# A change to a kernel

A Trainium2 kernel in raw Bass. Each change is traced through the code before it is run; then its result is given, and at the end why.

## The inputs

From the reference program:

~~~python
D_MODEL = 1024
BATCH = 1
SEQ = 512
DEPTH = 1
DEC_BATCH = 1
DEC_SEQ = 64
PAST_LEN = 512
CHUNK = 64
HEAD_DIM = 64
SWA_HEADS = 8
SWA_KV_HEADS = 2
SWA_GROUP = SWA_HEADS // SWA_KV_HEADS
WINDOW = 128
WINDOW_CHUNKS = WINDOW // CHUNK
SB_HEADS = 8
SB_BLOCK = 128
N_BUCKETS = 32
MAX_DISTANCE = 128
D_FF = 4 * D_MODEL
EPS = 1e-6
NEG_INF = -1e30
SWA_Q = SWA_HEADS * HEAD_DIM
SWA_KV = SWA_KV_HEADS * HEAD_DIM
SB_W = SB_HEADS * HEAD_DIM
D_IN = SWA_Q + 2 * SWA_KV + 3 * SB_W + 2 * D_MODEL
SPLITS = (SWA_Q, SWA_Q + SWA_KV, SWA_Q + 2 * SWA_KV, SWA_Q + 2 * SWA_KV + SB_W,
          SWA_Q + 2 * SWA_KV + 2 * SB_W, SWA_Q + 2 * SWA_KV + 3 * SB_W)
kernel_name = "streaming_swa_sink_stickbreak_hybrid_step"
_drawn_inputs = setup_inputs
def setup_inputs(seed: int = 0) -> dict:
    key = jax.random.key(seed)
    ks = jax.random.split(key, 20)
    f = jnp.float32
    def nrm(k, shape, scale):
        return jax.random.normal(k, shape, f) * scale
    swa_cache = min(WINDOW, PAST_LEN)
    return {
        "x_prompt": nrm(ks[0], (BATCH, SEQ, D_MODEL), 1.0),
        "x_sample": nrm(ks[1], (DEC_BATCH, DEC_SEQ, D_MODEL), 1.0),
        "cache_swa_k": nrm(ks[2], (DEPTH, DEC_BATCH, swa_cache, SWA_KV_HEADS, HEAD_DIM), 1.0),
        "cache_swa_v": nrm(ks[3], (DEPTH, DEC_BATCH, swa_cache, SWA_KV_HEADS, HEAD_DIM), 1.0),
        "cache_sb_k": nrm(ks[4], (DEPTH, DEC_BATCH, PAST_LEN, SB_HEADS, HEAD_DIM), 1.0),
        "cache_sb_v": nrm(ks[5], (DEPTH, DEC_BATCH, PAST_LEN, SB_HEADS, HEAD_DIM), 1.0),
        "rel_bias_table": nrm(ks[6], (N_BUCKETS, SWA_HEADS), 0.1),
        "g_norm1": 1.0 + nrm(ks[7], (DEPTH, D_MODEL), 0.05),
        "w_in": nrm(ks[8], (DEPTH, D_MODEL, D_IN), D_MODEL ** -0.5),
        "swa_sinks": nrm(ks[9], (DEPTH, SWA_HEADS), 0.5),
        "w_proj_a": nrm(ks[10], (DEPTH, SWA_Q, D_MODEL), SWA_Q ** -0.5),
        "w_proj_b": nrm(ks[11], (DEPTH, SB_W, D_MODEL), SB_W ** -0.5),
        "w_out": nrm(ks[12], (DEPTH, D_MODEL, D_MODEL), D_MODEL ** -0.5),
        "g_norm2": 1.0 + nrm(ks[13], (DEPTH, D_MODEL), 0.05),
        "w_up": nrm(ks[14], (DEPTH, D_MODEL, D_FF), D_MODEL ** -0.5),
        "w_down": nrm(ks[15], (DEPTH, D_FF, D_MODEL), D_FF ** -0.5),
        "g_final": 1.0 + nrm(ks[16], (D_MODEL,), 0.05),
    }
def setup_inputs(seed=0):
    import zlib
    import numpy as np
    out = dict(_drawn_inputs(seed))
    spreads = {}
    factors = {'cache_sb_k': 2.857, 'rel_bias_table': 8.0, 'swa_sinks': 8.0}
    for name, (base, spread) in spreads.items():
        noise = np.random.default_rng([zlib.crc32(name.encode()), seed]).standard_normal(out[name].shape)
        drawn = base * np.exp(spread * noise) if base else spread * noise
        out[name] = __import__('jax').numpy.asarray(drawn.astype(out[name].dtype))
    for name, factor in factors.items():
        out[name] = (out[name] * factor).astype(out[name].dtype)
    return out
~~~

## The kernel

This version passes the check below. Parts that the changes do not touch are left out, as marked.

~~~python
from contextlib import ExitStack
import numpy as np
import concourse.bass as bass
from concourse import mybir
F32 = mybir.dt.float32
F32R = mybir.dt.float32r
BF16 = mybir.dt.bfloat16
I32 = mybir.dt.int32
ALU = mybir.AluOpType
ACT = mybir.ActivationFunctionType
P = 128
D = 1024
KT = D // P
SEQ, NEW = 512, 64
TOK = SEQ + NEW
HALF = TOK // 2
TT = SEQ // P
PAST, WIN, CH = 512, 128, 64
HD, SBH, SWH, KVH = 64, 8, 8, 2
# ... lines 20 to 25 left out
QA, KA, VA, QB, KB, VB = 0, 4, 5, 6, 10, 14
# ... lines 27 to 31 left out
def width(t):
    return P if t < TT else NEW
def build(nc, x_prompt, x_sample, cache_swa_k, cache_swa_v, cache_sb_k, cache_sb_v, rel_table, g1, w_in, sinks,
          w_pa, w_pb, w_out, g2, w_up, w_down, gf, consts, onehot, y_prompt, y_sample, p_swa_k, p_swa_v,
          p_sb_k, p_sb_v, s_swa_k, s_swa_v, s_sb_k, s_sb_v):
    with ExitStack() as ctx:
        def sem(name):
            return ctx.enter_context(nc.semaphore(name))
# ... lines 40 to 48 left out
        w_hi = keep("w_hi", [P, 4, KT, P], F32R)
        w_lo = keep("w_lo", [P, 4, KT, P], F32R)
        raw = keep("raw", [P, 2, KT, 2 * P])
        a_hi = keep("a_hi", [P, KT, TOK], F32R)
        a_lo = keep("a_lo", [P, KT, TOK], F32R)
        xoff = top[0]
        xT = keep("xT", [P, KT, TOK])
        rms = keep("rms", [P, TOK])
        ident = keep("ident", [P, P])
# ... lines 58 to 60 left out
        mask2 = keep("mask2", [P, 2 * P], BF16)
        smask = keep("smask", [P, 4 * NEW], BF16)
        gcol = keep("gcol", [P, 2 * KT])
# ... lines 64 to 66 left out
        ss = keep("ss", [P, 8])
# ... lines 68 to 75 left out
        def work(name, shape, off, dt=F32):
            return at(name, shape, dt, wk + off)
        qkvT = work("qkvT", [P, QKV, TOK], 0)
        sp_hi = work("sp_hi", [P, SBW], 32256, F32R)
        sp_lo = work("sp_lo", [P, SBW], 37888, F32R)
        oa_hi = work("oa_hi", [P, 4, TOK], 43520, F32R)
        oa_lo = work("oa_lo", [P, 4, TOK], 43520 + 9216, F32R)
        gate = work("gate", [P, KT, TOK], 43520)
        m_a = work("m_a", [P, KT, TOK], 61952)
        ob_hi = work("ob_hi", [P, 4, TOK], 80384, F32R)
        ob_lo = work("ob_lo", [P, 4, TOK], 80384 + 9216, F32R)
# ... lines 87 to 94 left out
        qa_st = at("qa_st", [P, 2, 4, TOK], F32R, xoff)
# ... lines 96 to 103 left out
        va_st = work("va_st", [P, 6, KVH, 2, HD], 91648, F32R)
        vaR = work("vaR", [P, 3, P], 97792)
        kaR = work("kaR", [P, 2, P], 99328)
        ckaR = work("ckaR", [P, P], 100352)
        frow = work("frow", [SWH, RELS], 94976)
        oneh = work("oneh", [NB, RELS], 97024)
# ... lines 110 to 115 stand in the diff
        mg = work("mg", [P, 2, 2, TOK], 0)
        h_hi = work("h_hi", [P, KT, TOK], 0, F32R)
        h_lo = work("h_lo", [P, KT, TOK], 18432, F32R)
        sq_sum = work("sq_sum", [P, TOK], 36864)
        sq = work("sq", [P, 2, TOK], 39168)
        up_t = work("up_t", [P, 2, TOK], 43776)
        up_f = work("up_f", [P, 2, TOK], 48384)
        x_out = work("x_out", [P, TT + 1, D], 52992)
        gf_b = work("gf_b", [P, D], 73472)
        rrep2 = work("rrep2", [P, TT + 1, P], 77568)
        pan = ctx.enter_context(nc.psum_tensor("pan", [P, 2, 2, 512], F32))
        att = ctx.enter_context(nc.psum_tensor("att", [P, 4, 512], F32))
        x_spill = nc.dram_tensor("x_spill", [P, KT, TOK], F32, kind="Internal").ap()
        rel_rows = nc.dram_tensor("rel_rows", [SWH, RELS], F32, kind="Internal").ap()
        toep = nc.dram_tensor("toep", [P, SWH, RELS], F32, kind="Internal").ap()
        raw_in = [sem("raw_in0"), sem("raw_in1")]
# ... lines 132 to 138 stand in the diff
        xT_out, xT_ready, h_hi_ready, h_ready = sem("xT_out"), sem("xT_ready"), sem("h_hi_ready"), sem("h_ready")
        ss_ready, ss_out, mean_ready, root_ready, rtok_ready = sem("ss_ready"), sem("ss_out"), sem("mean_ready"), sem("root_ready"), sem("rtok_ready")
        rrep_ready, rms_out, rms_ready = sem("rrep_ready"), sem("rms_out"), sem("rms_ready")
        spilled = sem("spilled")
        frow_out, frow_ready, rows_out, toep_out, bias_in = sem("frow_out"), sem("frow_ready"), sem("rows_out"), sem("toep_out"), sem("bias_in")
        ca_in = sem("ca_in")
        va_out, va_hi = sem("va_out"), sem("va_hi")
        sw_staged, sc_out, max_ready = sem("sw_staged"), sem("sc_out"), sem("max_ready")
        negm_ready, snk_ready, exp_ready, den_ready, rden_ready = sem("negm_ready"), sem("snk_ready"), sem("exp_ready"), sem("den_ready"), sem("rden_ready")
        qa_hi_ready, ka_hi_ready, pT_split = sem("qa_hi_ready"), sem("ka_hi_ready"), sem("pT_split")
        p_ready, pT_out, pT_ready, swo_out, swo_hi, swo_taken = sem("p_ready"), sem("pT_out"), sem("pT_ready"), sem("swo_out"), sem("swo_hi"), sem("swo_taken")
        krows_out, vrows_out, vrows_ready, krows_ready = sem("krows_out"), sem("vrows_out"), sem("vrows_ready"), sem("krows_ready")
        csb_in, ckT_out, ckT_ready = sem("csb_in"), sem("ckT_out"), sem("ckT_ready")
        z_out, nabs_ready, e_ready, l_ready = sem("z_out"), sem("nabs_ready"), sem("e_ready"), sem("l_ready")
        sp_ready, sp_hi_ready, sp_split, tail_out, a_ready = sem("sp_ready"), sem("sp_hi_ready"), sem("sp_split"), sem("tail_out"), sem("a_ready")
        sbo_out, sbo_hi, sbo_taken = sem("sbo_out"), sem("sbo_hi"), sem("sbo_taken")
        kq_hi_ready, kq_ready, v_hi_ready, v_ready = sem("kq_hi_ready"), sem("kq_ready"), sem("v_hi_ready"), sem("v_ready")
        sp_added = sem("sp_added")
        a_hi_ready, a_split, ob_low, obt_ready = sem("a_hi_ready"), sem("a_split"), sem("ob_low"), sem("obt_ready")
        gate_ready, ma_gated = sem("gate_ready"), sem("ma_gated")
        mf_ready, m_hi_ready, m_ready = sem("mf_ready"), sem("m_hi_ready"), sem("m_ready")
        x_back = sem("x_back")
        sq_ready, sq_added, h2_hi_ready, h2_ready = sem("sq_ready"), sem("sq_added"), sem("h2_hi_ready"), sem("h2_ready")
        uf_ready, u_hi_ready, u_ready = sem("uf_ready"), sem("u_hi_ready"), sem("u_ready")
        xo_out, xo_ready, gf_in, y_ready_v, y_ready_a = sem("xo_out"), sem("xo_ready"), sem("gf_in"), sem("y_ready_v"), sem("y_ready_a")
        zero_ready, newton = sem("zero_ready"), sem("newton")
        stored = sem("stored")
        def sw_cols(t):
            return slice(0, WIN + NEW) if t == TT else slice(P, 2 * P) if t == 0 else slice(0, 2 * P)
# ... lines 168 to 170 left out
            return att[0:kn, 2, kb * 256:kb * 256 + 256].rearrange("p (e n) -> p e n", e=2)[:, :, 0:NEW]
        def proj_tile(n):
            return 4 * (n // 4) + 2 * (n % 2) + (n // 2) % 2
        def halves(ap):
            return ap.rearrange("p (h t) -> p h t", h=2)
        def pan_out(buf):
# ... lines 177 to 182 stand in the diff
            return (j + 2) % 4
        BANK = {"A": 0, "B": 512, "C": 1024}
        PROMPT_W = {"A": 512, "B": 512, "C": 384}
        SAMPLE_W = {"A": 512, "B": 512, "C": 256}
        PROMPT_KB = {0: (0, 0, 0, 512), 1: (2, 1024, 128, 384), 2: (1, 512, 256, 256), 3: (1, 768, 256, 256)}
        SAMPLE_KB = {0: (0, 0), 1: (0, 256), 2: (1, 512), 3: (1, 768), 4: (2, 1024)}
# ... lines 189 to 192 left out
        V_BANKS = (att[:, 3], pan[:, 1, 0], pan[:, 1, 1], att[:, 3], att[:, 3])
# ... lines 194 to 200 left out
        def _(sp_):
            def load(slot, d, view, free):
                if free is not None:
                    sp_.wait_ge(w_lo_ready, free)
                for h in range(2):
                    sp_.dma_start(raw[:, slot, 4 * h:4 * h + 4, :], view(h)).then_inc(raw_in[slot], 16)
            def wide(w, c):
                v = w.rearrange("(k p) n -> p k n", p=P)
                return lambda h: v[:, 4 * h:4 * h + 4, bass.ts(c, 256)]
# ... lines 210 to 232 stand in the diff
            sp_.dma_start(vaR[:, 1, :], cache_swa_v).then_inc(ca_in, 16)
            sp_.wait_ge(rows_out, 16)
# ... lines 235 to 241 stand in the diff
                load(0, None, wide(w_in, i * 2 + 4), i * 4 + 6)
            load(1, 9, proj(w_pa, 0), 16)
            load(0, 10, proj(w_pa, 1), 18)
            sp_.wait_ge(sw_staged, 1)
            for rows, prompt, sample in ((kaR[:, 0, :], p_swa_k, None), (vaR[:, 0, :], p_swa_v, None)):
                sp_.dma_start(prompt, rows).then_inc(stored, 16)
# ... lines 248 to 270 left out
            sp_.dma_start(xT[:], x_spill).then_inc(x_back, 16)
# ... lines 272 to 274 left out
            sp_.dma_start(gf_b[:], gf.unsqueeze(0).to_broadcast([P, D])).then_inc(gf_in, 16)
# ... lines 276 to 290 left out
        def _(pool):
            def split(slot, rs, j, ready):
                pool.wait_ge(w_hi_ready, ready)
                nc.gpsimd.tensor_tensor(w_lo[:, slot, :, :], raw[:, rs, :, j * P:(j + 1) * P],
                                        w_hi[:, slot, :, :].bitcast(F32), ALU.subtract).then_inc(w_lo_ready, 1)
# ... lines 296 to 300 left out
            def stage_low(i, q, done, count):
                pool.wait_ge(done, count)
                pool.wait_ge(kq_hi_ready, i * 2 + (q + 1))
                own, other = slice(q * HD, (q + 1) * HD), slice((1 - q) * HD, (2 - q) * HD)
                nc.gpsimd.tensor_tensor(q_lo[q][own], qkvT[own, i + QB, 0:SEQ], q_hi[q][own].bitcast(F32), ALU.subtract)
                nc.gpsimd.tensor_tensor(k_st[q][other], qkvT[own, i + KB, 0:SEQ], k_st[q][own].bitcast(F32), ALU.subtract)
                nc.gpsimd.tensor_tensor(q_lo[q][other], qkvT[own, i + QB, 0:SEQ], q_hi[q][own].bitcast(F32), ALU.subtract).then_inc(kq_ready, 1)
# ... lines 308 to 311 left out
            stage_low(0, 0, w_lo_ready, first_panel(5) + 3)
            split_body(5, (3,))
            stage_low(0, 1, w_lo_ready, first_panel(5) + 4)
            for q in range(2):
                split_body(6, (2 * q, 2 * q + 1))
                stage_low(1, q, w_lo_ready, first_panel(6) + 2 * q + 2)
            with pool.Fori(7, 9) as b:
                for j in range(4):
                    split_body(b, (j,))
                    pool.wait_ge(gate_ready, (b - 7) * 4 + j + 1)
                    nc.gpsimd.tensor_tensor(m_a[:, (b - 7) * 4 + j, :], m_a[:, (b - 7) * 4 + j, :],
                                            gate[:, (b - 7) * 4 + j, :], ALU.mult).then_inc(ma_gated, 1)
# ... lines 324 to 329 left out
        def _(act):
            def round_w(panel, j, loads):
                act.wait_ge(raw_in[1 - j // 2], loads * 32)
                act.wait_ge(tile_out, 2 * panel - 6)
                nc.scalar.activation(w_hi[:, slot4(j), :, :], raw[:, 1 - j // 2, :, (j % 2) * P:(j % 2 + 1) * P],
                                     ACT.Copy).then_inc(w_hi_ready, 1)
            def round_at(n):
                act.wait_ge(raw_in[n // 2 % 2], (n // 4 + 1) * 32)
                act.wait_ge(tile_out, 2 * n - 6)
                nc.scalar.activation(w_hi[:, n % 4, :, :], raw[:, n // 2 % 2, :, (n % 2) * P:(n % 2 + 1) * P], ACT.Copy).then_inc(w_hi_ready, 1)
# ... lines 340 to 369 stand in the diff
            act.wait_ge(frow_out, 1)
            nc.scalar.activation(frow[:], pan[0:SWH, 1, 0, 0:RELS], ACT.Copy).then_inc(frow_ready, 1)
            act.wait_ge(raw_in[1], 32)
            for j in range(2):
                nc.scalar.activation(w_hi[:, 2 + j, :, :], raw[:, 1, :, j * P:(j + 1) * P], ACT.Copy).then_inc(w_hi_ready, 1)
            for n in range(4, 11):
                round_at(n)
                if n == 5:
                    act.wait_ge(spilled, 16)
                    act.wait_ge(tile_taken, 2 * KA)
                    for e in range(2):
                        own = slice(e * HD, (e + 1) * HD)
                        nc.scalar.activation(qa_st[own, e], qkvT[own, QA:QA + 4, :], ACT.Copy).then_inc(qa_hi_ready, 1)
                if n == 8:
                    act.wait_ge(tile_taken, 2 * KA + 2)
                    for e in range(KVH):
                        own = slice(e * HD, (e + 1) * HD)
                        for half in (slice(0, HD), slice(HD, P)):
                            nc.scalar.activation(ka_hi[half, e, 0:SEQ], qkvT[own, KA, 0:SEQ], ACT.Copy)
                            last = nc.scalar.activation(ka_hi[half, e, SEQ + WIN:], qkvT[own, KA, SEQ:TOK], ACT.Copy)
                    last.then_inc(ka_hi_ready, 1)
            def exps(g):
                t, r = SW_ORDER[g % 5], g % 2
                w, ks = width(t), sw_cols(t)
                act.wait_ge(snk_ready, g + 1)
                for e in range(2):
                    nc.scalar.activation(s_sw[0:w, r, e, ks], s_sw[0:w, r, e, ks], ACT.Exp, bias=negm[0:w, r, e:e + 1],
                                         accum_out=den[0:w, r, e:e + 1])
                nc.scalar.activation(snk[0:w, r, :], snk[0:w, r, :], ACT.Exp).then_inc(exp_ready, 1)
            def normalise(g):
                t, r = SW_ORDER[g % 5], g % 2
                w, ks = width(t), sw_cols(t)
                act.wait_ge(rden_ready, g + 1)
                for e in range(2):
                    last = nc.scalar.activation(s_sw[0:w, r, e, ks], s_sw[0:w, r, e, ks], ACT.Copy, scale=rden[0:w, r, e:e + 1])
                last.then_inc(p_ready, 1)
            def take_pT(g):
                t, r = SW_ORDER[g % 5], g % 2
                act.wait_ge(pT_out, g + 1)
                if t == TT:
                    for kb, kn in ((0, P), (1, NEW)):
                        last = nc.scalar.activation(pT_hi[0:kn, r, 2 * kb:2 * kb + 2, 0:NEW], sample_pT(kb, kn), ACT.Copy)
# ... lines 412 to 433 left out
            for j in range(4):
                act.wait_ge(ckT_out, j + 1)
                nc.scalar.activation(cKT[:, j, :], att[:, 2 + j % 2, :], ACT.Copy).then_inc(ckT_ready, 1)
            round_at(21)
            def take_v_rows(n):
                t = V_ORDER[n]
                act.wait_ge(vrows_out, n + 1)
                nc.scalar.activation(vR[0:width(t), t, :], V_BANKS[n][0:width(t), :], ACT.Copy).then_inc(vrows_ready, 1)
# ... lines 442 to 469 left out
            def stage_high(i, q):
# ... lines 471 to 473 left out
                nc.scalar.activation(q_hi[q][other], qkvT[own, i + QB, 0:SEQ], ACT.Copy).then_inc(kq_hi_ready, 1)
            for u in range(2):
# ... lines 476 to 487 left out
                nc.scalar.activation(ob_hi[u * HD:(u + 1) * HD, :, SEQ:TOK], att[0:HD, 3, 0:4 * NEW].rearrange("p (h n) -> p h n", h=4),
                                     ACT.Copy).then_inc(sbo_hi, 1)
# ... lines 490 to 495 left out
            def sb_pair(i, with_gates=True, stage=True):
                for q in range(2):
# ... lines 498 to 512 left out
                    nc.scalar.activation(ob_hi[own, i, 0:SEQ], att[0:HD, 3, :], ACT.Copy).then_inc(sbo_hi, 1)
                    nc.scalar.activation(ob_lo[own, i, 0:SEQ], att[HD:P, 3, :], ACT.Copy).then_inc(ob_low, 1)
# ... lines 515 to 519 left out
            for n in range(KT):
                act.wait_ge(mf_ready, n + 1)
                nc.scalar.activation(a_hi[:, proj_tile(n), :], mg[:, n % 2, 1, :], ACT.Copy).then_inc(m_hi_ready, 1)
                if n % 2:
                    round_next(9, n // 2)
            for n in range(KT):
                act.wait_ge(tile_taken, 2 * (first_panel(10) + n) + 2)
                nc.scalar.activation(h_hi[:, n, :], xT[:, n, :], ACT.Copy, scale=gcol[:, KT + n:KT + n + 1]).then_inc(h2_hi_ready, 1)
                act.wait_ge(sq_added, n + 1)
                nc.scalar.activation(sq[:, n % 2, :], xT[:, n, :], ACT.Square).then_inc(sq_ready, 1)
                round_next(10 + n // 4, n % 4)
            def root(n):
                act.wait_ge(mean_ready, n)
                nc.scalar.activation(rtok[:, 0:TT + 1], ss[:, 0:TT + 1], ACT.Sqrt).then_inc(root_ready, 1)
            def up_body(c, i, norm=False):
                for j in range(4):
# ... lines 536 to 539 left out
                    nc.scalar.activation(a_hi[:, i * 4 + j, :], up_f[:, j % 2, :], ACT.Copy).then_inc(u_hi_ready, 1)
# ... lines 541 to 550 left out
            for n in range(KT):
                if n < 4:
                    round_next(26, n)
                act.wait_ge(tile_taken, 2 * (first_panel(26) + n) + 2)
                if n >= 2:
                    act.wait_ge(sq_added, 10 + n)
                nc.scalar.activation(sq[:, n % 2, :], xT[:, n, :], ACT.Square).then_inc(sq_ready, 1)
            root(3)
            act.wait_ge(rtok_ready, 3)
            for t in (1, 3):
# ... lines 561 to 566 stand in the diff
                nc.vector.memset(qscale[:, first:last_], value)
            def constants():
                dve.wait_ge(ident_in, 16)
                dve.wait_ge(const_in, 4 * 16)
                nc.vector.tensor_copy(suffix[:], cst[:, 0:P])
                nc.vector.tensor_scalar(prefix[:], cst[:, 0:P], -1.0, -1.0, ALU.mult, ALU.add)
                nc.vector.tensor_copy(ident_b[:], ident[:])
                nc.vector.memset(mask2[:, 0:P], NEG)
                nc.vector.tensor_copy(mask2[:, P:2 * P], cst[:, P:2 * P])
# ... lines 576 to 596 stand in the diff
                nc.vector.reciprocal(rtok[:, cols], rtok[:, cols]).then_inc(newton, 1)
                dve.wait_ge(newton, 3 * n - 2)
                nc.vector.scalar_tensor_tensor(out=corr[:, cols], in0=rtok[:, cols], scalar=-0.5, in1=rtok[:, cols],
                                               op0=ALU.mult, op1=ALU.mult).then_inc(newton, 1)
                dve.wait_ge(newton, 3 * n - 1)
                nc.vector.tensor_tensor(corr[:, cols], corr[:, cols], ss[:, cols], ALU.mult).then_inc(newton, 1)
                dve.wait_ge(newton, 3 * n)
                nc.vector.scalar_tensor_tensor(out=rtok[:, cols], in0=corr[:, cols], scalar=1.5, in1=rtok[:, cols],
                                               op0=ALU.add, op1=ALU.mult).then_inc(rtok_ready, 1)
                dve.wait_ge(rtok_ready, n)
                if spread:
                    out = (rrep, rrep2)[n - 1]
                    nc.vector.tensor_copy(out[:], rtok[:, 0:TT + 1].unsqueeze(2).to_broadcast([P, TT + 1, P])).then_inc(rrep_ready, 1)
# ... lines 610 to 616 stand in the diff
            dve.wait_ge(consts_ready, 1)
            def take_qkv(panel, tile, buf):
                dve.wait_ge(tile_out, 2 * panel + 2)
                nc.vector.scalar_tensor_tensor(out=halves(qkvT[:, tile, :]), in0=pan_out(buf), scalar=qscale_of(tile),
                                               in1=halves(rms[:]), op0=ALU.mult, op1=ALU.mult).then_inc(tile_taken, 2)
            def qscale_of(tile):
                return qscale[:, bass.ds(tile, 1)] if not isinstance(tile, int) else qscale[:, tile:tile + 1]
            for n in range(4):
                take_qkv(n, n, n % 2)
            def qa_low(e):
                own, other = slice(e * HD, (e + 1) * HD), slice((1 - e) * HD, (2 - e) * HD)
                dve.wait_ge(qa_hi_ready, e + 1)
                return nc.vector.tensor_tensor(qa_st[other, e], qkvT[own, QA:QA + 4, :], qa_st[own, e].bitcast(F32), ALU.subtract)
# ... lines 630 to 637 left out
            for n in range(KVH):
                own = slice(n * HD, (n + 1) * HD)
                for half in (slice(0, HD), slice(HD, P)):
                    nc.vector.tensor_tensor(ka_lo[half, n, 0:SEQ], qkvT[own, KA, 0:SEQ], ka_hi[own, n, 0:SEQ].bitcast(F32), ALU.subtract)
                    nc.vector.tensor_tensor(ka_lo[half, n, SEQ + WIN:], qkvT[own, KA, SEQ:TOK], ka_hi[own, n, SEQ + WIN:].bitcast(F32), ALU.subtract)
# ... lines 643 to 646 left out
            for n in range(KVH):
                for half in (slice(0, HD), slice(HD, P)):
# ... lines 649 to 655 left out
            for n in range(KVH):
                own = slice(n * HD, (n + 1) * HD)
# ... lines 658 to 669 left out
            def scores(g):
# ... lines 671 to 673 left out
                for e in range(2):
                    last = nc.vector.tensor_tensor_reduce(
                        out=s_sw[0:w, r, e, ks], in0=att[0:w, r, e * 256 + c0:e * 256 + c0 + ks.stop - ks.start],
                        in1=bias[0:w, 2 * pair + e, ks], scale=1.0, scalar=NEG, op0=ALU.add, op1=ALU.max,
                        accum_out=mx[0:w, r, e:e + 1])
# ... lines 679 to 681 left out
                nc.vector.scalar_tensor_tensor(out=negm[0:w, r, :], in0=mx[0:w, r, :], scalar=-1.0, in1=ns,
                                               op0=ALU.mult, op1=ALU.min).then_inc(negm_ready, 1)
                dve.wait_ge(negm_ready, g + 1)
                nc.vector.tensor_tensor(snk[0:w, r, :], negm[0:w, r, :], ns, ALU.subtract).then_inc(snk_ready, 1)
            def denominators(g):
                r, w = g % 2, width(SW_ORDER[g % 5])
                dve.wait_ge(exp_ready, g + 1)
                nc.vector.tensor_tensor(den[0:w, r, :], den[0:w, r, :], snk[0:w, r, :], ALU.add).then_inc(den_ready, 1)
# ... lines 690 to 703 left out
            def outputs(g):
# ... lines 705 to 711 left out
                for e in range(2):
                    cols = oa_hi[e * HD:(e + 1) * HD, pair, c0:c0 + w]
# ... lines 714 to 782 left out
            for part in range(2):
                with dve.Fori(2 * part, 2 * part + 2) as i:
                    if part:
                        dve.wait_ge(ma_gated, i * 4 - 4)
                    for q in range(2):
                        u = i * 2 + (2 + q)
                        w = i * 2 + q
                        def take_gate(j):
                            dve.wait_ge(tile_out, 2 * (first_panel(i + 5) + j) + 2)
                            nc.vector.tensor_tensor(halves(gate[:, (i - 2 * part) * 4 + j, :]), pan_out(j % 2), halves(rms[:]), ALU.mult).then_inc(tile_taken, 2)
# ... lines 793 to 795 left out
                        else:
# ... lines 797 to 799 left out
                            nc.vector.tensor_tensor(v_st[:, :, :, 1, :], v, v_st[:, :, :, 0, :].bitcast(F32), ALU.subtract).then_inc(v_ready, 1)
                        for n, bank in enumerate(PROMPT_ORDER):
                            cs = slice(BANK[bank], BANK[bank] + PROMPT_W[bank])
                            dve.wait_ge(a_hi_ready, w * 3 + (n + 1))
                            nc.vector.tensor_tensor(sp_lo[:, cs], sp[:, cs], sp_hi[:, cs].bitcast(F32), ALU.subtract).then_inc(a_split, 1)
# ... lines 805 to 809 left out
                        nc.vector.tensor_tensor(sp[own, 0:SEQ], att[0:HD, 3, :], ob_hi[own, i, 0:SEQ].bitcast(F32), ALU.subtract).then_inc(obt_ready, 1)
                        dve.wait_ge(obt_ready, w + 1)
                        dve.wait_ge(ob_low, w + 1)
                        nc.vector.tensor_tensor(ob_lo[own, i, 0:SEQ], sp[own, 0:SEQ], ob_lo[own, i, 0:SEQ].bitcast(F32), ALU.add).then_inc(sbo_taken, 1)
                        dve.wait_ge(sbo_taken, u + 1)
            def m_low(n):
                dve.wait_ge(m_hi_ready, n + 1)
                nc.vector.tensor_tensor(a_lo[:, proj_tile(n), :], mg[:, n % 2, 1, :], a_hi[:, proj_tile(n), :].bitcast(F32),
                                        ALU.subtract).then_inc(m_ready, 1)
            dve.wait_ge(ma_gated, KT)
            dve.wait_ge(gate_ready, 2 * KT)
            for n in range(KT):
                dve.wait_ge(tile_out, 2 * first_panel(9) + n + 1)
                nc.vector.tensor_tensor(halves(mg[:, n % 2, 0, :]), pan_out(n % 2), halves(gate[:, proj_tile(n), :]), ALU.mult).then_inc(tile_taken, 1)
                dve.wait_ge(tile_taken, 2 * first_panel(9) + n + 1)
                nc.vector.tensor_tensor(mg[:, n % 2, 1, :], mg[:, n % 2, 0, :], m_a[:, proj_tile(n), :], ALU.add).then_inc(mf_ready, 1)
# ... lines 826 to 830 left out
            for n in range(KT):
                dve.wait_ge(tile_out, 2 * (first_panel(10) + n) + 2)
                nc.vector.tensor_tensor(halves(xT[:, n, :]), pan_out(n % 2), halves(xT[:, n, :]), ALU.add).then_inc(tile_taken, 2)
                dve.wait_ge(h2_hi_ready, n + 1)
                nc.vector.scalar_tensor_tensor(out=h_lo[:, n, :], in0=xT[:, n, :], scalar=gcol[:, KT + n:KT + n + 1],
                                               in1=h_hi[:, n, :].bitcast(F32), op0=ALU.mult, op1=ALU.subtract).then_inc(h2_ready, 1)
                dve.wait_ge(sq_ready, n + 1)
                dve.wait_ge(sq_added, n + 2)
                nc.vector.tensor_tensor(sq_sum[:], sq_sum[:], sq[:, n % 2, :], ALU.add).then_inc(sq_added, 1)
            def mean(n):
                dve.wait_ge(ss_out, n)
                nc.vector.tensor_scalar(ss[:, 0:TT], att[:, 0, 0:TT], 1.0 / D, EPS, ALU.mult, ALU.add)
                nc.vector.tensor_scalar(ss[0:NEW, TT:TT + 1], att[0:NEW, 0, TT:TT + 1], 1.0 / D, EPS, ALU.mult, ALU.add).then_inc(mean_ready, 1)
            mean(1)
            token_rms(2)
            def up_body(c, i):
                for j in range(4):
                    dve.wait_ge(tile_out, 2 * (first_panel(c * 4 + i + 12) + j) + 2)
                    nc.vector.tensor_tensor(halves(up_t[:, j % 2, :]), pan_out(j % 2), halves(rms[:]), ALU.mult).then_inc(tile_taken, 2)
                    dve.wait_ge(tile_taken, 2 * (first_panel(c * 4 + i + 12) + j) + 2)
                    nc.vector.scalar_tensor_tensor(out=up_f[:, j % 2, :], in0=up_t[:, j % 2, :], scalar=0.0, in1=up_t[:, j % 2, :],
                                                   op0=ALU.max, op1=ALU.mult).then_inc(uf_ready, 1)
                    dve.wait_ge(u_hi_ready, c * 8 + i * 4 + (j + 1))
                    nc.vector.tensor_tensor(a_lo[:, i * 4 + j, :], up_f[:, j % 2, :], a_hi[:, i * 4 + j, :].bitcast(F32),
                                            ALU.subtract).then_inc(u_ready, 1)
            for i in range(2):
                up_body(0, i)
            with dve.Fori(0, 3) as c:
                with dve.Fori(0, 2) as i:
                    for j in range(4):
                        dve.wait_ge(tile_out, 2 * (first_panel(c * 4 + i + 14) + j) + 2)
                        nc.vector.tensor_tensor(halves(xT[:, i * 4 + j, :]), pan_out(j % 2), halves(xT[:, i * 4 + j, :]), ALU.add).then_inc(tile_taken, 2)
# ... lines 863 to 866 left out
            def take_rows(n):
# ... lines 868 to 872 left out
                nc.vector.tensor_tensor(x_out[0:NEW, TT, n * P:(n + 1) * P], att[0:NEW, b0 + 1, 0:P], gn[0:NEW, :], ALU.mult).then_inc(xo_ready, 1)
            for n in range(KT):
                dve.wait_ge(tile_out, 2 * (first_panel(26) + n) + 2)
                nc.vector.tensor_tensor(halves(xT[:, n, :]), pan_out(n % 2), halves(xT[:, n, :]), ALU.add).then_inc(tile_taken, 2)
                dve.wait_ge(sq_ready, KT + n + 1)
                dve.wait_ge(sq_added, 11 + n)
                nc.vector.tensor_tensor(sq_sum[:], sq_sum[:], sq[:, n % 2, :], ALU.add).then_inc(sq_added, 1)
# ... lines 880 to 885 left out
            for t in (0, 2, 4):
                w = width(t)
                nc.vector.tensor_scalar(x_out[0:w, t, :], x_out[0:w, t, :], rtok[0:w, t:t + 1], None, ALU.mult).then_inc(y_ready_v, 1)
        @block.tensor
        def _(pe):
            def mm3(out, wh, wl, xh, xl, first, last):
                for n, (w, x) in enumerate(((wh, xh), (wh, xl), (wl, xh))):
                    for h in range(2):
                        got = nc.tensor.matmul(out[:, h, 0:HALF], w, x[:, h * HALF:(h + 1) * HALF],
                                               start=first and n == 0, stop=last and n == 2)
                return got
            def panel(number, slot, buf, hi, lo, ks=range(KT), part=(0, KT), ready=None, taken=True):
                if part[0] == 0:
                    pe.wait_ge(w_lo_ready, number + 1)
                    if taken:
                        pe.wait_ge(tile_taken, 2 * number - 2)
                for n in range(*part):
                    k = ks[n]
                    if ready:
                        pe.wait_ge(ready[0], ready[1] + n + 1)
                    got = mm3(pan[:, buf, :, :], w_hi[:, slot, k, :], w_lo[:, slot, k, :], hi[:, k, :], lo[:, k, :], n == 0, n == KT - 1)
                if part[1] == KT:
                    got.then_inc(tile_out, 2)
            def half_panel(number, c2, slot, hi, lo, last=None, middle=None):
                if c2 == 0:
                    pe.wait_ge(w_lo_ready, number + 1)
                pe.wait_ge(tile_taken, 2 * number - 1 + c2)
                for k in range(4):
                    if middle and k == 2:
                        middle()
                    if last and k == 3:
# ... lines 917 to 952 stand in the diff
            pe.wait_ge(tile_taken, 12)
            pe.wait_ge(rms_ready, 1)
            pe.wait_ge(ca_in, 32)
            for t in range(TT):
                nc.tensor.transpose(att[:, 0, t * P:(t + 1) * P], qkvT[:, VA, t * P:(t + 1) * P], ident[:])
            nc.tensor.transpose(att[0:NEW, 1, 0:P], qkvT[:, VA, SEQ:TOK], ident[:])
            nc.tensor.transpose(att[:, 1, P:2 * P], qkvT[:, KA, SEQ - P:SEQ], ident[:])
            nc.tensor.transpose(att[0:NEW, 1, 2 * P:3 * P], qkvT[:, KA, SEQ:TOK], ident[:])
            nc.tensor.transpose(att[:, 1, 3 * P:4 * P], ckaR[:], ident[:]).then_inc(va_out, 1)
            panel(6, 2, 0, a_hi, a_lo, part=(2, KT))
            def scores(g):
# ... lines 964 to 967 left out
                for e in range(2):
                    for part in (ka_hi, ka_lo):
                        got = nc.tensor.matmul(att[0:width(t), r, e * 256:(e + 1) * 256], qa_st[:, e, pair, t * P:t * P + width(t)],
                                               part[:, pair // 2, k0:k0 + 256], start=part is ka_hi, stop=part is ka_lo)
                got.then_inc(sc_out, 1)
            def key_blocks(t):
                return [(0, TT, P), (1, TT + 1, NEW)] if t == TT else [(1, 0, P)] if t == 0 else [(0, t - 1, P), (1, t, P)]
            def transpose_p(g):
                t, r = SW_ORDER[g % 5], g % 2
                w = width(t)
# ... lines 978 to 980 left out
                for kb, _, kn in key_blocks(t):
                    for e in range(2):
                        c = (2 * kb + e) * P
                        got = nc.tensor.transpose(att[0:kn, 2, c:c + w], s_sw[0:w, r, e, kb * P:kb * P + kn], ident[0:w, 0:w])
                got.then_inc(pT_out, 1)
            def values(g):
# ... lines 987 to 991 left out
                for m, (kb, vt, kn, v_part, p_part) in enumerate(terms):
                    got = nc.tensor.matmul(att[0:HD, 3, 0:256].rearrange("p (e n) -> p e n", e=2)[:, :, 0:width(t)],
                                           va_st[0:kn, vt, g // 10, v_part, :], p_part[0:kn, r, 2 * kb:2 * kb + 2, 0:width(t)],
                                           start=m == 0, stop=m == len(terms) - 1)
                got.then_inc(swo_out, 1)
# ... lines 997 to 1011 left out
            def rows(first, t, bank, count):
                n = width(t)
                for f in range(4):
                    got = nc.tensor.transpose(bank[0:n, f * P:(f + 1) * P], qkvT[:, first + f, t * P:t * P + n], ident[:])
                got.then_inc(count, 1)
# ... lines 1017 to 1023 left out
            def cache_k(j):
# ... lines 1025 to 1028 left out
                for k in range(4):
                    got = nc.tensor.transpose(att[:, 2 + j % 2, k * P:(k + 1) * P], ckR[:, k, j * P:(j + 1) * P], ident[:])
                got.then_inc(ckT_out, 1)
# ... lines 1032 to 1042 left out
            def sample_scores(u):
                rows = slice(u * HD, (u + 1) * HD)
                acc(att[:, 2, 0:4 * NEW], ident_b[:], smask[:], start=True)
                for h in range(4):
                    got = acc(att[0:NEW, 2, h * NEW:(h + 1) * NEW], qkvT[rows, KB + h, SEQ:TOK], qkvT[rows, QB + h, SEQ:TOK], stop=h == 3)
                got.then_inc(z_out, 1)
                for kbs in ((2, 3), (0, 1)):
                    for kb in kbs:
                        bank, c = SAMPLE_KB[kb]
                        for h in range(4):
                            got = acc(att[:, bank, c % 512 + h * NEW:c % 512 + (h + 1) * NEW], cKT[rows, h, kb * P:(kb + 1) * P],
                                      qkvT[rows, QB + h, SEQ:TOK], start=kb % 2 == 0 and h == 0, stop=kb % 2 == 1 and h == 3)
                    got.then_inc(z_out, 1)
            def tails(u, order, banks, before_last=None):
                for n, bank in enumerate(order):
# ... lines 1058 to 1060 left out
                    for out, terms in banks[bank]:
                        for m, (matrix, lo, c, w) in enumerate(terms):
                            for part in (sp_hi, sp_lo):
                                got = acc(out[:, lo:lo + w], matrix[:], part[:, c:c + w], stop=m == len(terms) - 1 and part is sp_lo)
                    got.then_inc(tail_out, 1)
# ... lines 1066 to 1076 left out
            for u in range(2):
# ... lines 1078 to 1104 left out
                for h in range(4):
                    c = (2 * h + u) * HD
                    for kb in range(5):
                        v = vR[:, TT, c:c + HD] if kb == 4 else cV[:, kb, c:c + HD]
                        k0 = SAMPLE_KB[kb][1] + h * NEW
                        got = nc.tensor.matmul(att[0:HD, 3, h * NEW:(h + 1) * NEW], v, sp[:, k0:k0 + NEW], start=kb == 0, stop=kb == 4)
# ... lines 1111 to 1125 left out
            with pe.Fori(0, 4) as i:
                for q in range(2):
# ... lines 1128 to 1139 left out
                    for n, kbs in enumerate(((2, 3), (1,), (0,))):
                        pe.wait_ge(a_split, i * 6 + (3 * q + n + 1))
                        for kb in kbs:
                            _, c, q0, w = PROMPT_KB[kb]
                            v = v_st[:, kb, q].rearrange("p a n -> p (a n)")
                            acc(att[:, 3, q0:SEQ], v, sp_hi[:, c:c + w], start=kb == 2)
                            got = acc(att[:, 3, q0:SEQ], v, sp_lo[:, c:c + w], stop=kb == 0)
# ... lines 1147 to 1155 left out
            def feature_sums(n):
                for t in range(TT + 1):
                    w = width(t)
                    got = nc.tensor.matmul(att[0:w, 0, t:t + 1], sq_sum[:, t * P:t * P + w], ones1[:], start=True, stop=True)
# ... lines 1160 to 1175 left out
            def x_rows_out(n):
# ... lines 1177 to 1179 left out
                for t in range(TT + 1):
                    w, b0 = width(t), 2 * (n % 2)
                    out = att[:, b0, t * P:(t + 1) * P] if t < TT else att[0:NEW, b0 + 1, 0:P]
                    got = nc.tensor.transpose(out, xT[:, n, t * P:t * P + w], ident[:])
# ... lines 1184 to 1228 left out
~~~

## The check

Each version is built for the chip and then run in the instruction-level simulator with its race detector on. The run must end, and the outputs must be finite and agree with the reference within bounds. A version can fail by a data race, a semaphore race, a deadlock, NaN or inf, wrong values, a read of memory that it has not written, or a refusal by the build. The simulator fills memory that was never written with NaN and refuses most reads of bytes that still belong to an earlier tile.

## Change 1, to the kernel above

~~~diff
--- before.py
+++ after.py
@@ -110,6 +110,7 @@
         table = work("table", [NB, SWH], 99072)
         x_rows = work("x_rows", [P, TT + 1, D], 61952)
         junk = work("junk", [P, D], 82432)
+        junk_v = work("junk_v", [P, D], 32256)
         rrep = work("rrep", [P, TT + 1, P], 86528)
         cst = work("cst", [P, 320], 89088)
         grow = work("grow", [2 * KT, P], 99200)
@@ -132,7 +133,8 @@
         w_hi_ready, w_lo_ready = sem("w_hi_ready"), sem("w_lo_ready")
         tile_out = sem("tile_out")
         tile_taken = sem("tile_taken")
-        x_in, xs_in = [sem("x_in0"), sem("x_in1")], sem("xs_in")
+        x_in, xs_in = [sem("x_in%d" % q) for q in range(4)], sem("xs_in")
+        warm_ready, xa_ready, ss_v = sem("warm_ready"), sem("xa_ready"), sem("ss_v")
         ident_in, grow_in, const_in = sem("ident_in"), sem("grow_in"), sem("const_in")
         consts_ready = sem("consts_ready")
         gcol_out, gcol_ready = sem("gcol_out"), sem("gcol_ready")
@@ -177,6 +179,9 @@
             return pan[:, buf, :, 0:HALF]
         def att_wide(pair):
             return att[:, 2 * pair:2 * pair + 2, :].rearrange("p b n -> p (b n)")[:, 0:TOK]
+        def x_bank(k):
+            return pan[:, 1].rearrange("p b n -> p (b n)")[:, 0:TOK] if k % 3 == 2 else att_wide(k % 3)
+        ACT_X = (1, 4, 6)
         def first_panel(b):
             return b * 4 + 2
         def slot4(j):
@@ -210,23 +215,22 @@
             def proj(w, c):
                 v = w.rearrange("(k p) n -> p k n", p=P)
                 return lambda h: v[:, :, c * 512 + 256 * h:c * 512 + 256 * h + 256]
-            for part in range(2):
-                cols = slice(part * D // 2, (part + 1) * D // 2)
+            for part in range(4):
+                cols = slice(part * D // 4, (part + 1) * D // 4)
                 sp_.dma_start(x_rows[:, 0:TT, cols], x_prompt.rearrange("(t p) d -> p t d", p=P)[:, :, cols]).then_inc(x_in[part], 16)
                 if part == 0:
-                    sp_.dma_start(grow[0:KT, :], g1.rearrange("(k p) -> k p", p=P)).then_inc(grow_in, 16)
-                    sp_.dma_start(grow[KT:2 * KT, :], g2.rearrange("(k p) -> k p", p=P)).then_inc(grow_in, 16)
                     sp_.dma_start(x_rows[0:NEW, TT, :], x_sample).then_inc(xs_in, 16)
             load(0, 0, wide(w_in, 0), None)
             sp_.dma_start(nsink[:], sinks.unsqueeze(0).to_broadcast([P, SWH])).then_inc(const_in, 16)
             sp_.dma_start(table[:], rel_table).then_inc(const_in, 16)
             sp_.dma_start(oneh[:], onehot).then_inc(const_in, 16)
             sp_.dma_start(cst[:], consts[:, P:]).then_inc(const_in, 16)
-            sp_.wait_ge(x_in[1], 16)
+            sp_.wait_ge(x_in[3], 16)
             load(1, 1, wide(w_in, 1), None)
             load(0, 2, wide(w_in, 2), 2)
             sp_.dma_start(ckaR[:], cache_swa_k).then_inc(ca_in, 16)
-            sp_.wait_ge(xT_ready, KT)
+            sp_.wait_ge(xT_ready, KT - len(ACT_X))
+            sp_.wait_ge(xa_ready, len(ACT_X))
             sp_.dma_start(x_spill, xT[:]).then_inc(spilled, 16)
             sp_.wait_ge(frow_ready, 1)
             sp_.dma_start(rel_rows, frow[:]).then_inc(rows_out, 16)
@@ -235,7 +239,8 @@
             sp_.dma_start(toep, rel_rows.unsqueeze(0).to_broadcast([P, SWH, RELS])).then_inc(toep_out, 16)
             sp_.wait_ge(toep_out, 16)
             sp_.wait_ge(h_ready, KT)
-            sp_.wait_ge(ss_ready, TT + 1)
+            sp_.wait_ge(ss_ready, 3)
+            sp_.wait_ge(ss_v, 2)
             sp_.dma_start(bias[:], bass.AP(toep.tensor, P - 1, [[SWH * RELS - 1, P], [RELS, SWH], [1, 2 * P]])).then_inc(bias_in, 16)
             with sp_.Fori(0, 3) as i:
                 load(1, None, wide(w_in, i * 2 + 3), i * 4 + 4)
@@ -340,30 +345,26 @@
             def round_next(b, j):
                 round_w(first_panel(b) + 4 + j, j, b + 2 + (j // 2))
             act.dma_start(ident[:], consts[:, 0:P]).then_inc(ident_in, 16)
+            act.dma_start(grow[0:KT, :], g1.rearrange("(k p) -> k p", p=P)).then_inc(grow_in, 16)
+            act.dma_start(grow[KT:2 * KT, :], g2.rearrange("(k p) -> k p", p=P)).then_inc(grow_in, 16)
             act.preload_act_table(ACT.Sqrt)
             act.wait_ge(zero_ready, 1)
             act.wait_ge(gcol_ready, 1)
-            def squares(n, t):
-                w = width(t)
-                if t == TT:
-                    act.wait_ge(xs_in, 16)
-                elif t == 0:
-                    act.wait_ge(x_in[0], 16)
-                    act.wait_ge(x_in[1], 16)
-                if n:
-                    act.wait_ge(ss_ready, n)
-                nc.scalar.activation(junk[0:w, :], x_rows[0:w, t, :], ACT.Square, accum_out=ss[0:w, t:t + 1]).then_inc(ss_ready, 1)
+            def squares(t):
+                if t:
+                    act.wait_ge(ss_ready, t)
+                nc.scalar.activation(junk[:], x_rows[:, t, :], ACT.Square, accum_out=ss[:, t:t + 1]).then_inc(ss_ready, 1)
             for k in range(KT):
-                act.wait_ge(xT_ready, k + 1)
-                nc.scalar.activation(a_hi[:, k, :], xT[:, k, :], ACT.Copy, scale=gcol[:, k:k + 1]).then_inc(h_hi_ready, 1)
-                if k in (1, 4, 6, 7):
-                    n = (1, 4, 6, 7).index(k)
-                    squares(n, (TT, 0, 1, 2)[n])
-                if k in (3, 5):
+                act.wait_ge(xT_out, k + 1)
+                nc.scalar.activation(a_hi[:, k, :], x_bank(k), ACT.Copy, scale=gcol[:, k:k + 1]).then_inc(h_hi_ready, 1)
+                if k in ACT_X:
+                    nc.scalar.activation(xT[:, k, :], x_bank(k), ACT.Copy).then_inc(xa_ready, 1)
+                if k >= 6:
                     act.wait_ge(raw_in[0], 32)
-                    j = (k - 3) // 2
+                    j = k - 6
                     nc.scalar.activation(w_hi[:, j, :, :], raw[:, 0, :, j * P:(j + 1) * P], ACT.Copy).then_inc(w_hi_ready, 1)
-            squares(4, 3)
+            for t in range(3):
+                squares(t)
             act.wait_ge(mean_ready, 1)
             nc.scalar.activation(rtok[:, 0:TT + 1], ss[:, 0:TT + 1], ACT.Sqrt).then_inc(root_ready, 1)
             act.preload_act_table_set("natural_log_exp_and_others")
@@ -561,6 +562,7 @@
                 nc.scalar.activation(x_out[:, t, :], x_out[:, t, :], ACT.Copy, scale=rtok[:, t:t + 1]).then_inc(y_ready_a, 1)
         @block.vector
         def _(dve):
+            nc.vector.memset(mask2[:], 0.0).then_inc(warm_ready, 1)
             nc.vector.memset(ss[:], 1.0).then_inc(zero_ready, 1)
             nc.vector.memset(ones1[:], 1.0)
             for first, last_, value in ((0, 4, SCALE), (4, 6, 1.0), (6, 10, SCALE), (10, QKV, 1.0)):
@@ -576,21 +578,27 @@
                 for h in range(4):
                     nc.vector.tensor_copy(smask[:, h * NEW:(h + 1) * NEW], cst[:, 2 * P:2 * P + NEW])
                 nc.vector.tensor_scalar(nsink[:], nsink[:], -1.0, None, ALU.mult).then_inc(consts_ready, 1)
-            def h_low(k):
-                dve.wait_ge(h_hi_ready, k + 1)
-                dve.wait_ge(xT_ready, k + 1)
-                nc.vector.scalar_tensor_tensor(out=a_lo[:, k, :], in0=xT[:, k, :], scalar=gcol[:, k:k + 1],
-                                               in1=a_hi[:, k, :].bitcast(F32), op0=ALU.mult, op1=ALU.subtract).then_inc(h_ready, 1)
             for k in range(KT):
-                dve.wait_ge(xT_out, k + 1)
-                nc.vector.tensor_copy(xT[:, k, :], att_wide(k % 2)).then_inc(xT_ready, 1)
                 if k == 0:
                     dve.wait_ge(gcol_out, 1)
-                    nc.vector.tensor_copy(gcol[:], pan[:, 1, 1, 0:2 * KT]).then_inc(gcol_ready, 1)
+                    nc.vector.tensor_copy(gcol[:], pan[:, 0, 1, 0:2 * KT]).then_inc(gcol_ready, 1)
                     dve.wait_ge(gcol_ready, 1)
-                if k:
-                    h_low(k - 1)
-            h_low(KT - 1)
+                if k in ACT_X:
+                    dve.wait_ge(xa_ready, ACT_X.index(k) + 1)
+                else:
+                    dve.wait_ge(h_hi_ready, k + 1)
+                    nc.vector.tensor_copy(xT[:, k, :], x_bank(k)).then_inc(xT_ready, 1)
+                nc.vector.scalar_tensor_tensor(out=a_lo[:, k, :], in0=x_bank(k), scalar=gcol[:, k:k + 1],
+                                               in1=a_hi[:, k, :].bitcast(F32), op0=ALU.mult, op1=ALU.subtract).then_inc(h_ready, 1)
+            def squares(n, t):
+                w = width(t)
+                dve.wait_ge(zero_ready, 1)
+                if n:
+                    dve.wait_ge(ss_v, n)
+                nc.vector.tensor_tensor_reduce(out=junk_v[0:w, :], in0=x_rows[0:w, t, :], in1=x_rows[0:w, t, :], scale=1.0, scalar=0.0,
+                                               op0=ALU.mult, op1=ALU.add, accum_out=ss[0:w, t:t + 1]).then_inc(ss_v, 1)
+            squares(0, TT)
+            squares(1, 3)
             def token_rms(n, spread=True):
                 cols = slice(0, TT + 1)
                 dve.wait_ge(root_ready, n)
@@ -610,7 +618,8 @@
                     dve.wait_ge(rms_out, n)
                     nc.vector.tensor_copy(rms[:], att_wide(0)).then_inc(rms_ready, 1)
                     dve.wait_ge(rms_ready, n)
-            dve.wait_ge(ss_ready, TT + 1)
+            dve.wait_ge(ss_ready, 3)
+            dve.wait_ge(ss_v, 2)
             nc.vector.tensor_scalar(ss[:, 0:TT + 1], ss[:, 0:TT + 1], 1.0 / D, EPS, ALU.mult, ALU.add).then_inc(mean_ready, 1)
             token_rms(1)
             constants()
@@ -917,36 +926,53 @@
                         pe.wait_ge(*last)
                     got = mm3(pan[:, c2, :, :], w_hi[:, slot, 4 * c2 + k, :], w_lo[:, slot, 4 * c2 + k, :], hi[:, k, :], lo[:, k, :], k == 0, k == 3)
                 got.then_inc(tile_out, 1)
+            def warm(count):
+                for _ in range(count):
+                    nc.tensor.matmul(pan[:, 0, 0, 0:2 * P], mask2[:, 0:P], mask2[:], start=True, stop=True)
+            pe.wait_ge(warm_ready, 1)
+            warm(20)
             pe.wait_ge(ident_in, 16)
             for k in range(KT):
-                if k % 4 == 0:
-                    pe.wait_ge(x_in[k // 4], 16)
-                if k >= 2:
-                    pe.wait_ge(xT_ready, k - 1)
+                pe.wait_ge(x_in[k // 2], 16)
+                if k == 0:
+                    pe.wait_ge(xs_in, 16)
+                if k >= 3:
+                    pe.wait_ge(h_ready, k - 2)
+                    if k - 3 in ACT_X:
+                        pe.wait_ge(xa_ready, ACT_X.index(k - 3) + 1)
                 for t in range(TT + 1):
                     n = width(t)
-                    if k == 0 and t == TT:
-                        pe.wait_ge(xs_in, 16)
-                    got = nc.tensor.transpose(att_wide(k % 2)[:, t * P:t * P + n], x_rows[0:n, t, k * P:(k + 1) * P], ident[0:n, 0:n])
+                    got = nc.tensor.transpose(x_bank(k)[:, t * P:t * P + n], x_rows[0:n, t, k * P:(k + 1) * P], ident[0:n, 0:n])
                 got.then_inc(xT_out, 1)
-                if k == 1:
+                if k == 0:
                     pe.wait_ge(grow_in, 2 * 16)
-                    nc.tensor.transpose(pan[:, 1, 1, 0:2 * KT], grow[:], ident[0:2 * KT, 0:2 * KT]).then_inc(gcol_out, 1)
+                    nc.tensor.transpose(pan[:, 0, 1, 0:2 * KT], grow[:], ident[0:2 * KT, 0:2 * KT]).then_inc(gcol_out, 1)
+                warm(2)
+            pe.wait_ge(gcol_ready, 1)
+            pe.wait_ge(w_hi_ready, 1)
+            for k in range(KT):
+                pe.wait_ge(h_ready, k + 1)
+                for x in (a_hi, a_lo):
+                    for h in range(2):
+                        nc.tensor.matmul(pan[:, 0, h, 0:HALF], w_hi[:, 0, k, :], x[:, k, h * HALF:(h + 1) * HALF], start=k == 0 and x is a_hi, stop=False)
+            pe.wait_ge(w_lo_ready, 1)
+            for k in range(KT):
+                for h in range(2):
+                    got = nc.tensor.matmul(pan[:, 0, h, 0:HALF], w_lo[:, 0, k, :], a_hi[:, k, h * HALF:(h + 1) * HALF], start=False, stop=k == KT - 1)
+            got.then_inc(tile_out, 2)
             pe.wait_ge(const_in, 4 * 16)
             nc.tensor.matmul(pan[0:SWH, 1, 0, 0:RELS], table[:], oneh[:], start=True, stop=True).then_inc(frow_out, 1)
-            panel(0, 0, 0, a_hi, a_lo, ready=(h_ready, 0), taken=False)
             def spread_rms(n, rep):
                 pe.wait_ge(rrep_ready, n)
                 for t in range(TT + 1):
                     w = width(t)
                     got = nc.tensor.matmul(att_wide(0)[:, t * P:t * P + w], rep[0:w, t, :], ident[0:w, 0:w], start=True, stop=True)
                 got.then_inc(rms_out, 1)
-            pe.wait_ge(xT_ready, KT)
-            pe.wait_ge(h_hi_ready, KT)
+            pe.wait_ge(xa_ready, len(ACT_X))
+            pe.wait_ge(frow_ready, 1)
+            panel(1, 1, 1, a_hi, a_lo, part=(0, 6), taken=False)
             spread_rms(1, rrep)
-            pe.wait_ge(frow_ready, 1)
-            pe.wait_ge(gcol_ready, 1)
-            panel(1, 1, 1, a_hi, a_lo, taken=False)
+            panel(1, 1, 1, a_hi, a_lo, part=(6, KT), taken=False)
             for n in range(2, 6):
                 panel(n, n % 4, n % 2, a_hi, a_lo)
             panel(6, 2, 0, a_hi, a_lo, part=(0, 2))
~~~

### Trace

1. Hunks in order.
- `junk_v` [P, D] fp32 is added at work offset 32256.
- `x_in` grows to four semaphores; `warm_ready`, `xa_ready`, `ss_v` are new.
- `x_bank(k)`: k%3=0 is `att` banks 0-1, k%3=1 is `att` banks 2-3, k%3=2 is `pan[:, 1]`. `ACT_X = (1, 4, 6)`.
- SP: x loads in four quarters; the `grow` loads leave; the spill waits `xT_ready` 5 and `xa_ready` 3.
- SP: `bias` waits `ss_ready` 3 and `ss_v` 2.
- ACT: issues `grow`; reads `x_bank(k)` for `a_hi` and three `xT` tiles; rounds `w_hi` at k=6,7; squares t=0..2.
- DVE: zero memset of `mask2`, incrementing `warm_ready`.
- DVE: `gcol` from `pan[:, 0, 1]`; `xT` and `a_lo` from `x_bank(k)`; squares for t=4 and 3.
- DVE: the mean waits `ss_ready` 3, `ss_v` 2.
- PE: `warm` into `pan[:, 0, 0]`; transposes into `x_bank(k)`; panel 0 inlined; `frow` matmul moved after it; panel 1 split round `spread_rms`.

2. Start-up chain. Can it lock? PE k=0 waits `ident_in`, `x_in[0]`, `xs_in`, gives `xT_out` 1, waits `grow_in` 32 (two ACT DMAs, issued before any ACT wait), gives `gcol_out`. DVE copies `gcol` and gives `gcol_ready`. ACT passes and gives `h_hi_ready` 1. No cycle.

3. Bank rotation and reuse. k=0,3,6 use att0-1; k=1,4,7 att2-3; k=2,5 pan[1]. PE k=3 waits `h_ready` 1, the `a_lo` op for k=0, which followed `h_hi_ready` 1 and DVE's own copy. k=4 waits `h_ready` 2 and `xa_ready` 1. k=7 waits `h_ready` 5 and `xa_ready` 2. Each rewrite follows all readers of k-3. `x_in[k // 2]` covers columns 256·(k//2) onward: k=7 reads 896..1023, quarter 3. Correct.

4. ACT and DVE on one bank. The Trainium skill, "PSUM — Partial Sum Buffer", states that two engines on one bank and quadrant collide even read against read. For k=0, DVE waits `h_hi_ready` 1, which is ACT's only read. For k=1, DVE waits `xa_ready` 1, ACT's second read. For k=6 it waits `xa_ready` 3. The readers are serial. Does DVE see PE's write? ACT waited `xT_out` k+1 before those instructions, so the order is transitive.

5. Is `a_hi[:, k]` complete for DVE when k is in `ACT_X`? The `h_hi_ready` wait is skipped; DVE waits only on the next ACT instruction's completion. The same page calls the ScalarE queue strict FIFO, which orders issue; it does not state completion order. `dve.wait_ge(xa_ready, ...)` is the only printed line covering `a_hi[:, 1]`, `[:, 4]`, `[:, 6]`. This is a possible race, not a shown one. PE's reads of those tiles rest on the same chain through `h_ready`.

6. `gcol` bank. `pan[:, 0, 1]` is written at k=0; `warm(2)` writes `pan[:, 0, 0]`, a different bank. Panel 0 writes `pan[:, 0, 1]` after `pe.wait_ge(gcol_ready, 1)`. Closed by that line.

7. `mask2`. PE reads it after `warm_ready`, so it is written. `constants()` overwrites it after `token_rms(1)`. If `token_rms` waits `rms_out` 1, that increment sits on a later matmul. Otherwise DVE has still waited only up to `xT_out` 8, and the last `warm(2)` follows it. The printed `dve.wait_ge(rms_out, n)` sits in the indented tail of `token_rms`, with `spread` true at n=1. The Trainium skill, "TensorE: Matmul & The Clock Gate", states matmuls end in program order, so all warm reads are done. The first memset is ordered through `warm_ready` and PE.

8. Panel 0. `start=k == 0 and x is a_hi` is true once for h=0 and once for h=1, separate banks, so the warm leftovers and the `gcol` transpose are overwritten. Terms hi·hi, hi·lo, lo·hi match `mm3`. `w_hi_ready` 1 comes at ACT k=6, needing `xT_out` 7, `raw_in[0]` 32; PE waits for it only after k=7. `tile_out` gets 2 as before.

9. `frow` matmul into `pan[0:SWH, 1, 0]`. The last readers are k=5 (DVE copy and `a_lo`, ACT `a_hi`). PE has waited `h_ready` 8 inside panel 0. Panel 1 waits `frow_ready` 1. ACT gives it after the Sqrt, which needs `mean_ready`: `ss_ready` 3 and `ss_v` 2, neither depending on panel 1. `w_lo_ready` 2 needs the round at k=7. The split `part=(0, 6)` then `(6, KT)` keeps start at n=0, stop at n=7; `spread_rms` writes att0-1, another bank, whose k=6 readers are covered by `h_ready` 8 and `xa_ready` 3.

10. `xT_ready` now totals 5 (k=0,2,3,5,7); SP waits 5 plus `xa_ready` 3. All eight tiles are written before the spill. Any other `xT_ready` wait would lie in left-out lines.

11. Squares. ACT dropped its `x_in` and `xs_in` waits; `xT_out` 8 implies PE waited all four quarters and `xs_in`. DVE reaches the same through `xa_ready` 3 (k=6 needs `x_in[3]`). `junk` writes are chained by `ss_ready` t, `junk_v` by `ss_v` n. `ss` columns 0-2 (ACT) and 4, 3 (DVE) are disjoint; both wait `zero_ready`. Rows 64..127 of column 4 keep 1.0. `tensor_tensor_reduce` with `scalar=0.0`, add, gives the sum of squares. Both inputs start at partition 0.

12. `junk_v` bytes 32256..36351. `qkvT` tile size is 576·4 = 2304; 32256 = 14·2304. `VB` = 14 and `qscale` runs to `QKV` > 10, so tile 14 (32256..34559) and part of 15 overlap if `QKV` is 18 (ending 41472); its definition is left out. `sp_hi` shares offset 32256 by the existing layout. Those tiles are written by DVE long after `dve.wait_ge(ss_v, 2)`, and `junk_v` is never read. Later writers under other names precede their reads. `x_rows` (61952..82431) does not overlap.

13. Operand legality. The `a_lo` op has one PSUM tensor input, `a_hi` and `gcol` in SBUF. `x_bank` spans two banks for reads; the Trainium skill, "Advanced Engine Details and Errata", allows multi-bank reads. Transposes write 128 columns or fewer, t=4 at 512..575, within one bank. Warm output is 256 fp32 columns. `junk_v` is declared F32 over bytes later read as float32r by matmuls (`sp_hi`), under another name, after their own writers. Five semaphores are added.

14. `constants()` negates `nsink` and reads `cst`; its place is unchanged. `bias` waits cover both square streams and `h_ready` 8, hence all `x_rows` readers.

15. Weighing. No deadlock, overrun or value fault follows from the printed lines. The riskiest new access is DVE's read of `a_hi[:, k]` for k in `ACT_X`, closed only by `dve.wait_ge(xa_ready, ACT_X.index(k) + 1)` on the following ACT instruction; the same reliance appears where DVE's `xT` copy is covered by `h_ready` on the next op. A detector report there is possible. A pass is the forecast, with a data race the likeliest alternative.

Verdict before the run: it passes the check (chance of passing: 66 in 100).

### Result

The version passed the check. It also gave the right result on a Trainium2 chip.

## Why change 1 passed

A near version failed with a data race:

~~~text
PsumBankConflict: PSUM bank conflict (core 0): DVE READ(att) and the earlier Activation READ(att) both use PSUM bank 6, partitions 0-31, and nothing orders them: the earlier instruction is Activation instruction #6 and engine DVE is only synchronized with Activation instructions through #5.
Prior Instruction I-658 : ACT Activation out=[dt.float32@xT_54_set+576:[[4608, 128], [1, 576]]] in=[dt.float32@att_set+1024:[[2048, 128], [1, 576]], 0, 1, 0] func=ActivationFunctionType.Copy  update:S[xa_ready]++1
[cut]
~~~

From that version to this one:

~~~diff
--- before.py
+++ after.py
@@ -580,12 +580,13 @@
                 nc.vector.tensor_scalar(nsink[:], nsink[:], -1.0, None, ALU.mult).then_inc(consts_ready, 1)
             for k in range(KT):
-                dve.wait_ge(xT_out, k + 1)
-                if k not in ACT_X:
-                    nc.vector.tensor_copy(xT[:, k, :], x_bank(k)).then_inc(xT_ready, 1)
                 if k == 0:
                     dve.wait_ge(gcol_out, 1)
                     nc.vector.tensor_copy(gcol[:], pan[:, 0, 1, 0:2 * KT]).then_inc(gcol_ready, 1)
                     dve.wait_ge(gcol_ready, 1)
-                dve.wait_ge(h_hi_ready, k + 1)
+                if k in ACT_X:
+                    dve.wait_ge(xa_ready, ACT_X.index(k) + 1)
+                else:
+                    dve.wait_ge(h_hi_ready, k + 1)
+                    nc.vector.tensor_copy(xT[:, k, :], x_bank(k)).then_inc(xT_ready, 1)
                 nc.vector.scalar_tensor_tensor(out=a_lo[:, k, :], in0=x_bank(k), scalar=gcol[:, k:k + 1],
                                                in1=a_hi[:, k, :].bitcast(F32), op0=ALU.mult, op1=ALU.subtract).then_inc(h_ready, 1)
~~~

The weakest place is the new `x_bank(k)` scheme, where ACT and DVE both read the same PSUM banks. For k in `ACT_X`, ACT reads the bank twice: for `a_hi[:, k, :]` (`h_hi_ready`), then for `xT[:, k, :]` (`xa_ready`). The line that keeps this right is `dve.wait_ge(xa_ready, ACT_X.index(k) + 1)`, which holds DVE's `a_lo` read until ACT's second read is complete.

The near version had `dve.wait_ge(h_hi_ready, k + 1)` for every k, which covers ACT's first read only. The message names ACT's copy into `xT` with `S[xa_ready]++1`, reading `att_set+1024`, which is `att_wide(1)`. Its output offset 576 is tile k=1. DVE was synchronized through Activation #5 but not #6. The DVE instruction is cut from the message, but the code fixes it as the `a_lo` op for k=1: the near version has no DVE copy for k=1, and DVE's later reads of that bank follow PE's k=4 transposes, which wait for `xa_ready` 1.

The rule is the one step 4 cites: two engines on one bank and quadrant collide, read against read included, and readers can get wrong data. The message applies the same rule. The near version on a chip: not run.

Moving DVE's `xT` copy behind `h_hi_ready` orders the same kind of pair for k = 2, 3, 5, 7; for k=0 the near version's copy came before the `gcol` copy, and ACT waits for `gcol_ready` before its first read.

The trace in hindsight. The forecast was right. Step 4 decided it: it named the read-against-read bank rule and the `xa_ready` wait, the line the near version lacks.

Step 15 ranked the `a_hi` read above the bank conflict as the main risk. The message settles step 5's doubt for the checker: it counts synchronization through an instruction number, so a wait on ACT's `xT` copy covers the earlier `a_hi` write. For the chip, one correct run supports this without proving completion order.

Steps 10 (other `xT_ready` waits) and 12 (`QKV`) rested on left-out lines; the pass raised nothing there.

To carry over. When a change makes ScalarE and VectorE read the same PSUM bank and quadrant, list every read each engine makes on each loop trip, and check that the second engine waits, directly or through another engine, for the first engine's last read of that bank, not only its first.
